# A change to a kernel

A Trainium2 kernel in Tile for eight cores. Each change is traced through the code before it is run; then its result is given, and at the end why.

## The inputs

From the reference program:

~~~python
D_MODEL = 1024
BATCH = 1
SEQ = 1024
DEPTH = 1
GRID_W = 64
CTX_LEN = 256
MIX_WIDTH = D_MODEL
POOL_WIDTH = MIX_WIDTH // 2
S5_WIDTH = MIX_WIDTH - POOL_WIDTH
POOL_WINDOWS = (2, 4, 8, 16)
N_POOL_GROUPS = len(POOL_WINDOWS)
POOL_CH = POOL_WIDTH // N_POOL_GROUPS
S5_GROUP = 16
S5_GROUPS = S5_WIDTH // S5_GROUP
S5_STATE = 64
D_FF = 2816
N_MOD = 9
EPS = 1e-6
DT_MIN = 1e-3
DT_MAX = 1e-1
kernel_name = "hybrid_pool_s5_macaron_dit_layer"
_drawn_inputs = setup_float32
def setup_float32(seed: int = 0) -> dict:
    key = jax.random.key(0)
    ks = jax.random.split(key, 24)
    f32 = jnp.float32
    D, F, G, P = D_MODEL, D_FF, S5_GROUPS, S5_STATE
    nrm = lambda k, shape, s: jax.random.normal(k, shape, f32) * s
    n_idx = jnp.arange(P, dtype=f32)
    log_dt = jax.random.uniform(ks[14], (DEPTH, 2, G), f32, math.log(DT_MIN), math.log(DT_MAX))
    return {
        "x": nrm(ks[0], (BATCH, SEQ, D), 1.0),
        "c": nrm(ks[1], (BATCH, D), 1.0),
        "ctx": nrm(ks[2], (BATCH, CTX_LEN, D), 1.0),
        "c_ctx": nrm(ks[3], (D,), 1.0),
        "norm_g": 1.0 + nrm(ks[4], (DEPTH, 3, D), 0.02),
        "w_ada": nrm(ks[5], (DEPTH, D, N_MOD * D), 0.5 * D ** -0.5),
        "b_ada": nrm(ks[6], (DEPTH, N_MOD * D), 0.01),
        "ffn_w1": nrm(ks[7], (DEPTH, 2, D, F), D ** -0.5),
        "ffn_w3": nrm(ks[8], (DEPTH, 2, D, F), D ** -0.5),
        "ffn_w2": nrm(ks[9], (DEPTH, 2, F, D), F ** -0.5),
        "w_in": nrm(ks[10], (DEPTH, D, MIX_WIDTH), D ** -0.5),
        "pool_w": nrm(ks[11], (DEPTH, N_POOL_GROUPS, POOL_CH, POOL_CH), POOL_CH ** -0.5),
        "pool_scale": 1.0 + nrm(ks[12], (DEPTH, POOL_WIDTH), 0.02),
        "s5_a_re": -0.5 + nrm(ks[13], (DEPTH, 2, G, P), 0.01),
        "s5_a_im": math.pi * n_idx + nrm(ks[15], (DEPTH, 2, G, P), 0.01),
        "s5_log_dt": log_dt,
        "s5_b_re": nrm(ks[16], (DEPTH, G, P, S5_GROUP), (2.0 * S5_GROUP) ** -0.5),
        "s5_b_im": nrm(ks[17], (DEPTH, G, P, S5_GROUP), (2.0 * S5_GROUP) ** -0.5),
        "s5_c_re": nrm(ks[18], (DEPTH, 2, G, S5_GROUP, P), (2.0 * P) ** -0.5),
        "s5_c_im": nrm(ks[19], (DEPTH, 2, G, S5_GROUP, P), (2.0 * P) ** -0.5),
        "s5_d": nrm(ks[20], (DEPTH, S5_WIDTH), 1.0),
        "s5_w_glu": nrm(ks[21], (DEPTH, S5_WIDTH, S5_WIDTH), S5_WIDTH ** -0.5),
        "w_out": nrm(ks[22], (DEPTH, MIX_WIDTH, D), MIX_WIDTH ** -0.5),
        "final_g": 1.0 + nrm(ks[23], (D,), 0.02),
    }
def setup_float32(seed=0):
    import zlib
    import numpy as np
    out = dict(_drawn_inputs(seed))
    spreads = {}
    factors = {'ctx': 64.0,
     'c_ctx': 64.0,
     'norm_g': 8.0,
     'b_ada': 5.814,
     'pool_scale': 70.92,
     's5_a_re': 64.0,
     's5_a_im': 51.872,
     's5_log_dt': 63.64,
     's5_b_re': 64.0,
     's5_b_im': 64.0,
     's5_c_re': 64.0,
     's5_c_im': 64.0,
     'final_g': 25.312,
     's5_d': 3.399,
     's5_w_glu': 4.553}
    for name, (base, spread) in spreads.items():
        noise = np.random.default_rng([zlib.crc32(name.encode()), seed]).standard_normal(out[name].shape)
        drawn = base * np.exp(spread * noise) if base else spread * noise
        out[name] = __import__('jax').numpy.asarray(drawn.astype(out[name].dtype))
    for name, factor in factors.items():
        out[name] = (out[name] * factor).astype(out[name].dtype)
    return out
def setup_inputs():
    return {k: jnp.asarray(v).astype(jnp.bfloat16) for k, v in setup_float32(0).items()}
~~~

## The kernel

This version passes the check below. Parts that the changes do not touch are left out, as marked.

~~~python
import math
import numpy as np
import ml_dtypes
from concourse import mybir
import concourse.bass as bass
from concourse.replica_groups import PhysicalAddress, get_dma_mask_from_physical, logical_to_physical_core_id
AF = mybir.ActivationFunctionType
ALU = mybir.AluOpType
AX = mybir.AxisListType
BF = mybir.dt.bfloat16
F32 = mybir.dt.float32
G = [list(range(8))]
ALL8 = ("core_a", "core_b", "hbm")
MAGIC = 12582912.0
TWO_PI = 6.283184
EPS = 1e-6
UP = [(0, 256), (256, 384), (640, 384), (1024, 384)]
DN = [(0, 2), (2, 3), (5, 3), (8, 3)]
def input_shard_spec():
    return {
        "x": (None, ALL8[:2], None),
        "ctx": (None, ALL8[:2], None),
# ... lines 23 to 37 left out
def _win(n, w):
    lo = w // 2
    hi = w - 1 - lo
    m = np.zeros((n, n))
    for t in range(n):
        a, b = max(t - lo, 0), min(t + hi + 1, n)
        m[t, a:b] = 1.0 / (b - a)
    return m
def _pool_table():
    t = np.zeros((4, 128, 192), np.float32)
    for k, w in enumerate((2, 4, 8, 16)):
        wr, wc = _win(16, w), _win(64, w)
        for p in range(128):
            for R in range(8):
                t[k, p, R * 16:R * 16 + 16] = wr[:, 2 * R + p // 64]
            t[k, p, 128:192] = wc[:, p % 64]
    return t.reshape(512, 192)
def _bc(ap, axis, n):
    ap = ap.unsqueeze(axis)
    shape = list(ap.shape)
    shape[axis] = n
    return ap.to_broadcast(shape)
def kernel(tc, ins, outs):
    nc = tc.nc
    out = outs[0]
    V, S, P, T = nc.vector, nc.scalar, nc.gpsimd, nc.tensor
    ET = mybir.EngineType
    def mask_to(src_phys, dst_phys):
        return get_dma_mask_from_physical(src_phys, dst_phys)
    def ppair(cc, out_ap, in_ap, sem):
        n = 0
        for arm in tc.SwitchCoreId([ET.Pool], n=128):
            me = arm.logical
            peer = me - me % 8 + ((me % 8) ^ 1)
            pp = logical_to_physical_core_id(peer, arm.node_id_4, trn_type="TRN2")
            pa = PhysicalAddress.from_phys(pp)
            mask = mask_to(arm.pa.phys, pp)
            n = bin(mask).count("1")
            cc.remote_dma(out_ap, in_ap, remote_sem=sem, pid=pa.pnc, routing_id=pa.rid, dma_engine_mask=mask)
        return n
    stream_no = [0]
    def stream():
        stream_no[0] += 1
        return "s%d" % stream_no[0]
    def pair_send(dst, src):
        with tc.collective(replica_groups=G, shared_outs=[dst], sems=1, stream=stream()) as cc:
            (recv,) = cc.sems
            n = ppair(cc, dst, src, recv)
            cc.wait_inc(recv, n, acquire=[dst])
    def all_gather(dst, src):
        with tc.collective(replica_groups=G, shared_outs=[dst], sems=1, stream=stream()) as cc:
            (recv,) = cc.sems
            cc.remote_dma_broadcast_einops(dst, src, remote_sem=recv, repeat="R p f -> S p R f")
            cc.wait_inc(recv, 16, acquire=[dst])
    def all_to_all(dst, src):
        with tc.collective(replica_groups=G, shared_outs=[dst], sems=1, stream=stream()) as cc:
            (recv,) = cc.sems
            cc.remote_dma_broadcast_einops(dst, src, remote_sem=recv, rearrange="R p S f -> S p R f")
            cc.wait_inc(recv, 16, acquire=[dst])
    ident_d = nc.inline_tensor(np.eye(128).astype(ml_dtypes.bfloat16), name="ident_c")
    pool_d = nc.inline_tensor(_pool_table(), name="pool_c")
    steps = np.concatenate([np.arange(17), np.arange(80)]).astype(np.float32)
    steps_d = nc.inline_tensor(np.tile(steps, (128, 1)), name="steps_c")
    with tc.sbuf_pool(name="sb", bufs=1) as sb, tc.psum_pool(name="ps", bufs=2) as ps, \
            tc.manual_schedule(engines={ET.PE, ET.Activation, ET.DVE, ET.SP}):
        def t_(shape, dt, name, tag=None):
            return sb.tile(shape, dt, name=name, tag=tag or name)
        cnt = [0]
        def p_(tag, shape=(128, 512), dt=F32):
            cnt[0] += 1
            return ps.tile(list(shape), dt, name="p%s%d" % (tag, cnt[0]), tag=tag)
        def act_set(n):
            S.preload_act_table_set(n)
        SILU, GELU = "silu_and_others", "gelu_apprx_tanh_and_others"
        def rsqrt_(o, i, e=EPS, eng=V):
            eng.tensor_scalar(out=o, in0=i, scalar1=e, scalar2=None, op0=ALU.add)
            P.tensor_tensor(out=o, in0=o, in1=mhalf[:].to_broadcast(list(o.shape)), op=ALU.pow)
        def dep(a, b):
            tc.add_manual_dep(a.ins, b.ins.name, mybir.DependencyInfo(mybir.DependencyClass.Sync, mybir.DependencyReason.DATA), reason="pace")
        wq = []
        def ld(o, i, after=None, depth=2):
            d = nc.sync.dma_start(out=o, in_=i)
            if len(wq) >= depth:
                dep(d, wq[-depth])
            if after is not None:
                dep(d, after)
            wq.append(d)
        def rows(ap, o, n):
            return ap.rearrange("(k p) f -> p k f", p=128)[:, o:o + n, :]
        def cols(ap, o, n):
            return ap.rearrange("(k p) f -> p k f", p=128)[:, :, o:o + n]
        def w2_slice(w2p, m):
            for i, (o, n) in enumerate(DN[:len(w2p)]):
                if o <= m < o + n:
                    return w2p[i][:, m - o, :]
        act_set(SILU)
        ident = t_([128, 128], BF, "ident")
        vecs = t_([100, 128], BF, "vecs")
        vec2 = t_([68, 128], BF, "vec2")
# ... lines 137 to 140 left out
        x_ctx = t_([64, 1024], BF, "x_ctx")
        steps_t = t_([128, 97], F32, "steps_t")
        ptab = t_([128, 192], F32, "ptab")
        b_re = t_([128, 2, 16], BF, "b_re")
# ... lines 145 to 150 left out
        D = nc.sync.dma_start
# ... lines 152 to 157 left out
        S.dma_start(out=x_own[:], in_=ins["x"][0, bass.ds(ja * 128, 128), :])
        S.dma_start(out=x_oth[:], in_=ins["x"][0, bass.ds((1 - ja) * 128, 128), :])
        pid = nc.sync.partition_id()
        jj = pid % 2
        D(out=x_ctx[0:32, :], in_=ins["ctx"][0, bass.ds(jj * 32, 32), :])
        D(out=x_ctx[32:64, :], in_=ins["ctx"][0, bass.ds((1 - jj) * 32, 32), :])
        D(out=vecs[0:72, :], in_=ins["b_ada"][0].rearrange("(r p) -> r p", p=128))
        D(out=vecs[72:96, :], in_=ins["norm_g"][0].rearrange("a (r p) -> (a r) p", p=128))
        D(out=vecs[96:100, :], in_=ins["pool_scale"][0].rearrange("(r p) -> r p", p=128))
        P.memset(vec2[:], 0.0)
        D(out=vec2[0:4, :], in_=ins["s5_a_re"][0].rearrange("d (q g) p -> (d q) (g p)", g=2))
        D(out=vec2[4:8, :], in_=ins["s5_a_im"][0].rearrange("d (q g) p -> (d q) (g p)", g=2))
        D(out=vec2[32:34, 0:32], in_=ins["s5_d"][0].rearrange("(a c) -> a c", a=2))
        D(out=vec2[64:68, 0:2], in_=ins["s5_log_dt"][0].rearrange("d (q g) -> (d q) g", g=2))
        def late_small():
            D(out=steps_t[:], in_=steps_d[:, :])
            D(out=b_re[:], in_=ins["s5_b_re"][0].rearrange("(q g) p c -> (g p) q c", g=2))
            D(out=b_im[:], in_=ins["s5_b_im"][0].rearrange("(q g) p c -> (g p) q c", g=2))
            yield
            for ri, nm in enumerate(("s5_c_re", "s5_c_im")):
                for h in range(4):
                    r0 = ri * 64 + h * 16
                    D(out=crow[r0:r0 + 16, :].rearrange("c (g p) -> c g p", g=2),
                      in_=ins[nm][0, h // 2, 2 * (h % 2):2 * (h % 2) + 2].rearrange("g c p -> c g p"))
                    if h % 2:
                        yield
            D(out=ptab[:], in_=pool_d[bass.ds((pid // 2) * 128, 128), :])
        Xt = t_([128, 2, 2, 2, 16, 2, 16], BF, "Xt")
        Yt = t_([128, 2, 2, 2, 17, 2, 16], BF, "Yt")
        P.memset(Xt[:], 0.0)
        P.memset(Yt[:], 0.0)
        halfpi = t_([128, 1], F32, "halfpi")
        ones = t_([128, 128], BF, "ones")
        ss = t_([128, 3], F32, "ss")
        V.memset(halfpi[:], math.pi / 2)
        V.memset(ones[:], 1.0 / 1024)
        V.memset(ss[:], 1.0)
        enat = t_([128, 17], F32, "enat")
        V.memset(enat[:], math.e)
        mhalf = t_([128, 1], F32, "mhalf")
        V.memset(mhalf[:], -0.5)
        sc = t_([128, 2], BF, "sc")
        S.activation(out=sc[:], in_=ccol[:], func=AF.Silu)
        vt = t_([128, 114], F32, "vt")
        mod = t_([128, 72, 2], F32, "mod")
        red, parts = [], []
        def ada_part(c0, n, nm):
            pp = p_("c", (128, n, 2))
            for i in range(n):
                T.matmul(pp[:, i, :], wada[:, (c0 + i) * 128:(c0 + i + 1) * 128], sc[:], start=True, stop=True)
            part = t_([128, n * 2], F32, "part" + nm)
            parts.append(V.tensor_copy(part[:], pp[:].rearrange("p a b -> p (a b)")))
            every = t_([128, 8, n * 2], F32, "every" + nm)
            all_gather(every[:], part[:])
            def fin():
                red.append(V.tensor_reduce(out=mod[:, c0:c0 + n, :].rearrange("p a b -> p (a b)"), in_=every[:].rearrange("p r x -> p x r"), axis=AX.X, op=ALU.add))
                V.tensor_add(mod[:, c0:c0 + n, :], mod[:, c0:c0 + n, :], _bc(vt[:, c0:c0 + n], 2, 2))
            return fin
        fin1 = ada_part(0, 16, "1")
        ld(wA[0][:], cols(ins["ffn_w1"][0, 0], *UP[0]), parts[0])
        ld(wB[0][:], cols(ins["ffn_w3"][0, 0], *UP[0]))
        junk = t_([128, 1024], BF, "junk")
        junk2 = t_([128, 1024], BF, "junk2")
        rs = t_([128, 3], F32, "rs")
        S.activation(out=junk[:], in_=x_own[:], func=AF.Square, scale=1.0 / 32, accum_out=ss[:, 0:1])
        rsqrt_(rs[:, 0:1], ss[:, 0:1], eng=P)
        V.scalar_tensor_tensor(out=junk2[:], in0=x_oth[:], scalar=1.0 / 1024, in1=x_oth[:], op0=ALU.mult, op1=ALU.mult, accum_out=ss[:, 1:2])
        rsqrt_(rs[:, 1:2], ss[:, 1:2], eng=P)
        S.activation(out=junk[0:64, :], in_=x_ctx[:], func=AF.Square, scale=1.0 / 32, accum_out=ss[0:64, 2:3])
        P.tensor_scalar(out=rs[0:64, 2:3], in0=ss[0:64, 2:3], scalar1=EPS, scalar2=None, op0=ALU.add)
        P.tensor_tensor(out=rs[0:64, 2:3], in0=rs[0:64, 2:3], in1=mhalf[0:64, :], op=ALU.pow)
        xn_own = t_([128, 1024], BF, "xn_own")
        xn_oth = t_([128, 1024], BF, "xn_oth")
# ... lines 231 to 237 left out
        V.tensor_scalar(out=xn_own[:], in0=x_own[:], scalar1=rs[:, 0:1], scalar2=None, op0=ALU.mult)
        V.tensor_scalar(out=xn_oth[:], in0=x_oth[:], scalar1=rs[:, 1:2], scalar2=None, op0=ALU.mult)
        V.tensor_scalar(out=xn_ctx[:], in0=x_ctx[:], scalar1=rs[0:64, 2:3], scalar2=None, op0=ALU.mult)
# ... lines 241 to 267 left out
        A1 = t_([128, 8, 2], F32, "A1")
        V.scalar_tensor_tensor(out=A1[:], in0=mod[:, 8:16, :], scalar=1.0, in1=_bc(vt[:, 72:80], 2, 2), op0=ALU.add, op1=ALU.mult)
        hT = t_([128, 8, 320], BF, "hT")
        for k in range(8):
# ... lines 272 to 274 left out
            for o, i, x in ((lat_o, lat_i, 0), (ctx_o, ctx_i, 1)):
                if k in (1, 3, 6):
                    S.activation(out=o, in_=i, func=AF.Identity, scale=A1[:, k, x:x + 1], bias=mod[:, k, x:x + 1])
                else:
                    V.tensor_scalar(out=o, in0=i, scalar1=A1[:, k, x:x + 1], scalar2=mod[:, k, x:x + 1], op0=ALU.mult, op1=ALU.add)
        xT = t_([128, 8, 160], F32, "xT")
        BT = t_([128, 2, 2, 2, 4, 128], BF, "BT")
# ... lines 282 to 287 left out
        dg = t_([128, 2, 128], BF, "dg")
        def xs_(ri, d, q, a, n):
            return Xt[:, ri, d, q, a:a + n].rearrange("p t g c -> p (t g c)")
        def ys_(ri, d, q, a, n):
            return Yt[:, ri, d, q, a:a + n].rearrange("p t g c -> p (t g c)")
        def s5_tables():
            for q in range(1, 4):
                V.tensor_copy(vec2[32:34, 32 * q:32 * q + 32], vec2[32:34, 0:32])
            ldc = t_([68, 2], BF, "ldc")
            V.tensor_copy(ldc[64:68, :], vec2[64:68, 0:2])
            V.tensor_copy(vec2[64:68, :].rearrange("r (g p) -> r g p", g=2), _bc(ldc[64:68, :], 2, 64))
            yield
            v2_ps = p_("d", (128, 68), BF)
            T.transpose(v2_ps[:], vec2[:], ident[0:68, 0:68])
            V.tensor_copy(vt[:, 100:108], v2_ps[:, 0:8])
            V.tensor_copy(vt[:, 108:110], v2_ps[:, 32:34])
            V.tensor_copy(vt[:, 110:114], v2_ps[:, 64:68])
            S.copy(xT[:, :, 0:128], tr_own[:])
            S.copy(xT[:, :, 128:160], tr_ctx[:])
            dt = t_([128, 4], F32, "dt")
            P.tensor_tensor(out=dt[:], in0=enat[:, 0:4], in1=vt[:, 110:114], op=ALU.pow)
            ar, ai = vt[:, 100:104], vt[:, 104:108]
            rho = t_([128, 4], F32, "rho")
            V.tensor_mul(rho[:], ar, dt[:])
            en = t_([128, 4, 17], F32, "en")
            V.tensor_tensor(out=en[:], in0=_bc(rho[:], 2, 17), in1=_bc(steps_t[:, 0:17], 1, 4), op=ALU.mult)
            P.tensor_tensor(out=en[:], in0=_bc(enat[:], 1, 4), in1=en[:], op=ALU.pow)
            un = t_([128, 4], F32, "un")
            V.scalar_tensor_tensor(out=un[:], in0=ai, scalar=1.0 / (2 * math.pi), in1=dt[:], op0=ALU.mult, op1=ALU.mult)
            rnd = t_([128, 4], F32, "rnd")
            def frac(u, r):
                V.tensor_scalar(out=r, in0=u, scalar1=MAGIC, scalar2=MAGIC, op0=ALU.add, op1=ALU.subtract)
                V.tensor_sub(u, u, r)
            frac(un[:], rnd[:])
            phi = t_([128, 4], F32, "phi")
            V.tensor_scalar(out=phi[:], in0=un[:], scalar1=16.0, scalar2=None, op0=ALU.mult)
            frac(phi[:], rnd[:])
            yield
            ang = t_([128, 4, 97], F32, "ang", "xn_own")
            r2 = t_([128, 4, 97], F32, "r2", "xn_oth")
            V.tensor_tensor(out=ang[:, :, 0:17], in0=_bc(un[:], 2, 17), in1=_bc(steps_t[:, 0:17], 1, 4), op=ALU.mult)
            V.tensor_tensor(out=ang[:, :, 17:97], in0=_bc(phi[:], 2, 80), in1=_bc(steps_t[:, 17:97], 1, 4), op=ALU.mult)
            frac(ang[:], r2[:])
            sn = t_([128, 4, 97], F32, "sn", "xn_ctx")
            S.activation(out=sn[:], in_=ang[:], func=AF.Sin, scale=TWO_PI)
            V.scalar_tensor_tensor(out=r2[:], in0=ang[:], scalar=-1.0, in1=ang[:], op0=ALU.mult, op1=ALU.max)
            cs = t_([128, 4, 97], F32, "cs", "junk2")
            S.activation(out=cs[:], in_=r2[:], func=AF.Sin, scale=-TWO_PI, bias=halfpi[:])
            yield
            pr = t_([128, 4, 17], F32, "pr")
            pi = t_([128, 4, 17], F32, "pi")
            V.tensor_mul(pr[:], en[:], cs[:, :, 0:17])
            V.tensor_mul(pi[:], en[:], sn[:, :, 0:17])
            den = t_([128, 4], F32, "den")
            d2 = t_([128, 4], F32, "d2")
            nr = t_([128, 4], F32, "nr")
            cr = t_([128, 4], F32, "cr")
            ci = t_([128, 4], F32, "ci")
            V.tensor_mul(den[:], ar, ar)
            V.tensor_mul(d2[:], ai, ai)
            V.tensor_add(den[:], den[:], d2[:])
            V.reciprocal(out=den[:], in_=den[:])
            V.tensor_scalar(out=nr[:], in0=pr[:, :, 1], scalar1=-1.0, scalar2=None, op0=ALU.add)
            ni = pi[:, :, 1]
            V.tensor_mul(cr[:], nr[:], ar)
            V.tensor_mul(d2[:], ni, ai)
            V.tensor_add(cr[:], cr[:], d2[:])
            V.tensor_mul(cr[:], cr[:], den[:])
            V.tensor_mul(ci[:], ni, ar)
            V.tensor_mul(d2[:], nr[:], ai)
            V.tensor_sub(ci[:], ci[:], d2[:])
            V.tensor_mul(ci[:], ci[:], den[:])
            bb = t_([128, 2, 2, 2, 16], F32, "bb")
            tb = t_([128, 2, 16], F32, "tb")
            for d in range(2):
                crd = _bc(cr[:, 2 * d:2 * d + 2], 2, 16)
                cid = _bc(ci[:, 2 * d:2 * d + 2], 2, 16)
                V.tensor_mul(bb[:, 0, d], b_re[:], crd)
                V.tensor_mul(tb[:], b_im[:], cid)
# ... lines 367 to 371 left out
            def outer(dst, dst_ri, d, pw_r, pw_i, v_r, v_i, n, op):
                e = (dst_ri + 2 * d) % 2
                t1 = t_([128, 2, 17, 16], F32, "t1_%d%d%d" % (n, d, dst_ri), ("x_own", "t1b")[e])
                t2 = t_([128, 2, 17, 16], F32, "t2_%d%d%d" % (n, d, dst_ri), ("x_oth", "t2b")[e])
                V.tensor_tensor(out=t1[:, :, 0:n, :], in0=_bc(pw_r, 3, 16), in1=_bc(v_r, 2, n), op=ALU.mult)
                V.tensor_tensor(out=t2[:, :, 0:n, :], in0=_bc(pw_i, 3, 16), in1=_bc(v_i, 2, n), op=ALU.mult)
                for g, eng in ((1, P), (0, V)):
                    h = slice(64 * g, 64 * g + 64)
                    for q in range(2):
                        eng.tensor_tensor(out=dst[h, dst_ri, d, q, :, g, :], in0=t1[h, q, 0:n, :], in1=t2[h, q, 0:n, :], op=op)
            for d in range(2):
                dd = slice(2 * d, 2 * d + 2)
                xr = pr[:, dd, 15::-1] if d == 0 else pr[:, dd, 0:16]
                xi = pi[:, dd, 15::-1] if d == 0 else pi[:, dd, 0:16]
                outer(Xt, 0, d, xr, xi, bb[:, 0, d], bb[:, 1, d], 16, ALU.subtract)
                yield
                outer(Xt, 1, d, xr, xi, bb[:, 1, d], bb[:, 0, d], 16, ALU.add)
                yield
            cT_ps = p_("c", (128, 128), BF)
# ... lines 391 to 397 left out
            V.tensor_scalar(out=rsn[:, 1], in0=sn[:, :, 17:97], scalar1=-1.0, scalar2=None, op0=ALU.mult)
            V.tensor_copy(coef[:], _bc(en[:, :, 16], 2, 80))
            V.memset(coef[:, :, 0:1], 0.0)
            for q in range(2):
                V.tensor_scalar(out=dg[:, q, :], in0=ident[:], scalar1=vt[:, 108 + q:109 + q], scalar2=None, op0=ALU.mult)
            yield
            for d in range(2):
                dd = slice(2 * d, 2 * d + 2)
                yr = pr[:, dd, 0:17] if d == 0 else pr[:, dd, 16::-1]
                yi = pi[:, dd, 0:17] if d == 0 else pi[:, dd, 16::-1]
                outer(Yt, 0, d, yr, yi, cT[:, 0, d], cT[:, 1, d], 17, ALU.subtract)
                yield
                outer(Yt, 1, d, yr, yi, cTi[:, d], cTn[:, d], 17, ALU.add)
                yield
        def s5_bt(d, q):
            bp = p_("c", (128, 8, 128), BF)
            for ri in range(2):
                for s in range(4):
                    T.transpose(bp[:, ri * 4 + s, :], Xt[:, ri, d, q, 4 * s:4 * s + 4].rearrange("p t g c -> p (t g c)"), ident[:])
            S.copy(BT[:, d, q].rearrange("p r s m -> p (r s) m"), bp[:])
        def s5_m(q):
# ... lines 419 to 432 left out
        def pool_tables():
            for R in range(8):
                for h in range(2):
                    P.tensor_tensor(out=w2_slice(pt, R)[:, 512 * h:512 * h + 512].rearrange("p (r c) -> p r c", c=64),
                                        in0=_bc(ptab[:, R * 16 + 8 * h:R * 16 + 8 * h + 8], 2, 64), in1=_bc(ptab[:, 128:192], 1, 8), op=ALU.mult)
        tabs = s5_tables()
        next(tabs)
        def up(w1p, w3p, rhs, n, act, cb=None, hold=None):
            for i, (o, wd) in enumerate(UP):
                for mm in range(wd // 128):
# ... lines 443 to 445 left out
                    for k in range(8):
                        T.matmul(p1[:, 0:n], w1p[i][:, k, mm * 128:(mm + 1) * 128], rhs[:, k, :], start=(k == 0), stop=(k == 7))
                    for k in range(8):
                        T.matmul(p3[:, 0:n], w3p[i][:, k, mm * 128:(mm + 1) * 128], rhs[:, k, :], start=(k == 0), stop=(k == 7))
                    sg = sb.tile([128, 320], BF, name="sg%d" % cnt[0], tag="sg%d" % (m % 2))
                    S.activation(out=sg[:, 0:n], in_=p1[:, 0:n], func=AF.Silu)
                    mi = V.tensor_mul(act[:, m, :], sg[:, 0:n], p3[:, 0:n])
                    if hold is not None:
                        hold.append(mi)
                    if cb:
                        cb(m)
        fin2 = []
        def cb(m):
            next(tabs, 1)
            if m in (6, 7):
                s5_bt(0, m - 6)
            if m in (9, 10):
                s5_bt(1, m - 9)
            if m == 9:
                fin2.append(ada_part(16, 56, "2"))
        act1 = t_([128, 11, 320], BF, "act1", "act")
        up(wA, wB, hT[:], 320, act1[:], cb)
        for _ in tabs:
            pass
        pool_tables()
        act_set(GELU)
        wout = [t_([128, n, 1024], BF, "wout%d" % i, "wB%d" % i) for i, (o, n) in enumerate(DN[:3])]
        wglu = t_([128, 4, 512], BF, "wglu", "wB3")
        w3b = [t_([128, 8, n], BF, "w3b%d" % i, "wA%d" % i) for i, (o, n) in enumerate(UP)]
        poolw = t_([128, 4, 128], BF, "poolw")
        fgb = t_([128, 1024], BF, "fgb")
        win = t_([128, 8, 1024], BF, "win", "wada")
        for o, n in DN[:3]:
            ld(win[:, o:o + n, :], rows(ins["w_in"][0], o, n))
        ld(poolw[:], ins["pool_w"][0].rearrange("k c d -> c k d"))
        ld(fgb[:], ins["final_g"][0:1024].partition_broadcast(128))
        for i in range(3):
            ld(wout[i][:], rows(ins["w_out"][0], *DN[i]))
        ld(wglu[:], ins["s5_w_glu"][0].rearrange("(k p) f -> p k f", p=128))
        for i in range(4):
            ld(w3b[i][:], cols(ins["ffn_w3"][0, 1], *UP[i]))
        GR = [(0, 3), (3, 3), (6, 2)]
        snd = t_([128, 8, 160], BF, "snd")
        rcv = t_([128, 8, 160], BF, "rcv", "every2")
        A2 = t_([128, 8, 2], F32, "A2")
        A3 = t_([128, 8], F32, "A3")
        g1 = t_([128, 8, 2], F32, "g1")
        g3 = t_([128, 8], F32, "g3")
        xs = t_([128, 8, 162], BF, "xs")
        xa2 = t_([128, 8, 129], BF, "xa2", "xn_oth")
        gb = t_([128, 16], BF, "gb")
        gbc = t_([128, 1024], BF, "gbc")
        g5bc = t_([128, 1024], BF, "g5bc", "xn_ctx")
        for gi, (o, n) in enumerate(GR):
# ... lines 500 to 504 left out
            if gi == 0:
                fin2[0]()
                V.tensor_scalar(out=g1[:], in0=mod[:, 16:24, :], scalar1=0.5, scalar2=None, op0=ALU.mult)
                V.scalar_tensor_tensor(out=A2[:], in0=mod[:, 32:40, :], scalar=1.0, in1=_bc(vt[:, 80:88], 2, 2), op0=ALU.add, op1=ALU.mult)
                V.scalar_tensor_tensor(out=A3[:], in0=mod[:, 56:64, 0], scalar=1.0, in1=vt[:, 88:96], op0=ALU.add, op1=ALU.mult)
                V.tensor_scalar(out=g3[:], in0=mod[:, 64:72, 0], scalar1=0.5, scalar2=None, op0=ALU.mult)
# ... lines 511 to 518 left out
        for gt in range(2):
            for h in range(2):
                gp = p_("c")
                for k in range(4):
                    T.matmul(gp[:, 128 * k:128 * k + 128], gb[:, 8 * gt + 4 * h + k:8 * gt + 4 * h + k + 1].to_broadcast([128, 128]), ident[:], start=(k == 0), stop=(k == 3))
                S.copy((g5bc, gbc)[gt][:, 512 * h:512 * h + 512], gp[:])
        x1 = t_([128, 8, 160], F32, "x1", "hT")
        sq = t_([128, 8, 160], BF, "sq")
        wi = [p_("a", (128, 3, 162)), p_("a", (128, 3, 162)), p_("b", (128, 3, 162))]
        sp = p_("b", (128, 160))
        def w_in_step(k):
            for sl in range(8):
                o = wi[sl // 3]
                T.matmul(o[0:64, sl % 3, :], win[:, k, 512 + sl * 64:512 + sl * 64 + 64], xs[:, k, :], start=(k == 0 and sl % 3 == 0), stop=(k == 7 and sl in (2, 5, 7)), tile_position=(0, 0))
                T.matmul(o[64:128, sl % 3, :], win[:, k, sl * 64:sl * 64 + 64], xs[:, k, :], start=(k == 0 and sl % 3 == 0), stop=(k == 7 and sl in (2, 5, 7)), tile_position=(0, 64))
        LC = ((0, 128, 0), (128, 160, 1))
# ... lines 535 to 537 left out
        for k in range(8):
            for a, b, x in LC:
                V.scalar_tensor_tensor(out=xT[:, k, a:b], in0=rcv[:, k, a:b], scalar=g1[:, k, x:x + 1], in1=xT[:, k, a:b], op0=ALU.mult, op1=ALU.add)
                S.activation(out=xA[:, k % 2, a:b], in_=xT[:, k, a:b], func=AF.Copy, scale=A2[:, k, x:x + 1])
            pd = p_("cd"[k % 2], (128, 160))
            for m in range(11):
                T.matmul(pd[:], w2_slice(w2a, m)[:, k * 128:(k + 1) * 128], act1[:, m, 0:160], start=(m == 0), stop=(m == 10))
            def mk_x1():
                for a, b, x in LC:
                    V.scalar_tensor_tensor(out=x1[:, k, a:b], in0=pd[:, a:b], scalar=g1[:, k, x:x + 1], in1=xT[:, k, a:b], op0=ALU.mult, op1=ALU.add)
            if k == 7:
                mk_x1()
            for a, b, x in LC:
                V.scalar_tensor_tensor(out=xs[:, k, a:b], in0=pd[:, a:b], scalar=gA[:, k, x:x + 1], in1=xA[:, k % 2, a:b], op0=ALU.mult, op1=ALU.add)
            if k < 7:
                mk_x1()
            S.activation(out=sq[:, k, :], in_=x1[:, k, :], func=AF.Square)
            if k >= 1:
                w_in_step(k - 1)
        for k in range(8):
            T.matmul(sp[:], ones[:], sq[:, k, :], start=(k == 0), stop=(k == 7))
        w_in_step(7)
        w1b = [t_([128, 8, n], BF, "w1b%d" % i, "wC%d" % i) for i, (o, n) in enumerate(UP)]
        rbc = t_([128, 162], F32, "rbc")
        V.memset(rbc[:, 160:162], 1.0)
        rsqrt_(rbc[:, 0:160], sp[:])
        pay = t_([128, 8, 162], BF, "pay", "snd")
        for i, (o, n) in enumerate(GR):
            V.tensor_tensor(out=pay[:, o:o + n, :], in0=wi[i][:, 0:n, :], in1=_bc(rbc[:], 1, n), op=ALU.mult)
        rx = t_([128, 8, 162], BF, "rx", "every2")
        all_to_all(rx[:], pay[:])
        s5_m(0)
        s5_m(1)
        nid = t_([128, 128], BF, "nid")
        V.tensor_scalar(out=nid[:], in0=ident[:], scalar1=-1.0, scalar2=None, op0=ALU.mult)
        idh = t_([128, 128], BF, "idh")
        V.tensor_scalar(out=idh[:], in0=ident[:], scalar1=0.5, scalar2=None, op0=ALU.mult)
        for k in range(4):
            V.tensor_mul(w2_slice(wout, k), w2_slice(wout, k), g5bc[:])
        mixb = t_([128, 3328], BF, "mixb", "act")
        u4 = mixb[:, 0:768].rearrange("p (a b) -> p a b", a=2)
        prx = mixb[:, 768:1280].rearrange("p (a b) -> p a b", a=8)
        ry_t = mixb[:, 1280:1792].rearrange("p (a b) -> p a b", a=8)
        yz = mixb[:, 1792:2816].rearrange("p (a b) -> p a b", a=8)
        st = mixb[:, 2816:3328].rearrange("p (r a b) -> p r a b", r=2, a=4)
        ub = t_([128, 2, 2], F32, "ub")
        ups = [p_("a"), p_("a")]
        for q in range(2):
            for qq in range(4):
                T.matmul(ups[q][32 * qq:32 * qq + 32, 0:320], ident[0:64, q * 32:q * 32 + 32], rx[0:64, :, qq:160:4], start=True, stop=True, tile_position=(0, 32 * qq))
            for qq in range(4):
                T.matmul(ups[q][32 * qq:32 * qq + 32, 320:322], ident[0:64, q * 32:q * 32 + 32], rx[0:64, 0, 160:162], start=True, stop=True, tile_position=(0, 32 * qq))
        ubc = [V.tensor_copy(ub[:, q, :], ups[q][:, 320:322]) for q in range(2)]
        for q in range(2):
# ... lines 592 to 594 left out
            else:
                S.activation(out=u4[:, q, 64:320].rearrange("p (r m) -> p r m", m=32), in_=uv[:, :, 0:32], func=AF.Identity, bias=ub[:, q, 0:1])
            V.tensor_scalar(out=u4[:, q, 0:64].rearrange("p (r m) -> p r m", m=8), in0=uv[:, :, 32:40], scalar1=ub[:, q, 1:2], scalar2=None, op0=ALU.add)
        for q in range(2):
# ... lines 599 to 633 left out
        for d in range(2):
# ... lines 635 to 637 left out
            cf = coef[:, dd, :].rearrange("p a b -> p (a b)")
            cc_ = _bc(rc[:, dd, :], 1, 2)
            V.tensor_mul(pa1[:], w[:], cc_)
            V.tensor_mul(pb1[:], w[:, 1::-1], rsn[:, :, dd, :])
# ... lines 642 to 657 left out
        for q in range(2):
            S.activation(out=yg[:, :, q, :], in_=y[q][:].rearrange("p (s m) -> p s m", m=32), func=AF.Gelu_apprx_tanh)
        late = t_([128, 3, 512], BF, "late", "Yt")
        ry = ry_t.rearrange("p r (a m) -> p r a m", a=2)
        all_to_all(ry_t, yg[:].rearrange("p r a m -> p r (a m)"))
# ... lines 663 to 673 left out
        def wo(k, dc):
            return w2_slice(wout, k)[:, dc * 128:(dc + 1) * 128]
        for dc in range(8):
            T.matmul(mix[dc // 2][:, dc % 2, :], ident[:], x1b[:, dc, :], start=(dc % 2 == 0), stop=False)
        for dc in range(8):
            for k in range(4):
                T.matmul(mix[dc // 2][:, dc % 2, :], wo(k, dc), yz[:, k, :], start=False, stop=False)
        yh_ps = p_("a", (128, 4, 128))
        ryv = ry.rearrange("p (j r) a m -> p r a j m", r=2)
        for qq in range(4):
            for r2 in range(2):
                for q in range(2):
                    b0 = (r2 * 2 + q) * 32
                    T.matmul(yh_ps[b0:b0 + 32, :, qq:128:4], idh[:, 32 * qq:32 * qq + 32], ryv[:, r2, q], start=True, stop=True, tile_position=(0, b0))
        V.tensor_copy(yh[:, 0:2], yh_ps[:, 0:2])
        yhc = S.copy(yh[:, 2:4], yh_ps[:, 2:4])
        ld(w1b[3][:], cols(ins["ffn_w1"][0, 1], *UP[3]), yhc)
        for i in range(2):
            ld(w2b[i][:], rows(ins["ffn_w2"][0, 1], *DN[i]))
        gl = [p_("b", (128, 2, 128)), p_("b", (128, 2, 128))]
        for j in range(4):
            for k in range(4):
                T.matmul(gl[j // 2][:, j % 2, :], wglu[:, k, j * 128:(j + 1) * 128], yh[:, k, :], start=(k == 0), stop=(k == 3))
            if j % 2:
                jj2 = slice(j - 1, j + 1)
                S.activation(out=th[:, jj2], in_=gl[j // 2][:], func=AF.Tanh)
                V.scalar_tensor_tensor(out=yz[:, 4 + j - 1:4 + j + 1, :], in0=th[:, jj2], scalar=1.0, in1=yh[:, jj2], op0=ALU.add, op1=ALU.mult)
        act_set(SILU)
        x2b = t_([128, 8, 128], BF, "x2b", "xn_own")
        for dc in range(8):
            for k in range(4, 8):
                T.matmul(mix[dc // 2][:, dc % 2, :], wo(k, dc), yz[:, k, :], start=False, stop=(k == 7 and dc % 2 == 1))
            if dc % 2:
                for k in (dc - 1, dc):
                    V.tensor_scalar(out=xa2[:, k, 0:128], in0=mix[k // 2][:, k % 2, :], scalar1=A3[:, k:k + 1], scalar2=None, op0=ALU.mult)
                S.activation(out=sq[:, dc - 1:dc + 1, 0:128], in_=mix[dc // 2][:], func=AF.Square)
        for i in range(4):
            V.tensor_copy(x2b[:, 2 * i:2 * i + 2, :], mix[i][:])
        rb2 = t_([128, 129], F32, "rb2")
        rbo = t_([128, 129], F32, "rbo")
        V.memset(rb2[:, 128:129], 1.0)
        xa2o = t_([128, 8, 129], BF, "xa2o", "xn_ctx")
        def rstd2():
            sp2 = p_("a", (128, 128))
            for k in range(8):
                T.matmul(sp2[:], ones[:], sq[:, k, 0:128], start=(k == 0), stop=(k == 7))
            rsqrt_(rb2[:, 0:128], sp2[:])
            with tc.collective(replica_groups=G, shared_outs=[xa2o[:], rbo[:]], sems=2, stream=stream()) as cc:
                sa, sbm = cc.sems
                n = ppair(cc, xa2o[:], xa2[:], sa)
                cc.wait_inc(sa, n, acquire=[xa2o[:]])
                n = ppair(cc, rbo[:], rb2[:], sbm)
                cc.wait_inc(sbm, n, acquire=[rbo[:]])
        fin = t_([128, 2, 7, 512], BF, "fin", "wada")
        P.memset(fin[:], 0.0)
        act2 = t_([128, 2, 11, 128], BF, "act2", "act")
        xb = t_([128, 2048], F32, "xb", "BT")
        xtail = t_([128, 2, 512], F32, "xtail", "Xt")
        for i in range(5):
            P.tensor_mul(w2_slice(w2b, i), w2_slice(w2b, i), gbc[:])
        hold = []
        def up2(rhs, rb, act, mid=None, cb=None):
            for i, (o, wd) in enumerate(UP):
                for mm in range(wd // 128):
                    m = o // 128 + mm
                    p1 = p_("a")
                    p3 = p_("b")
                    for k in range(8):
                        T.matmul(p1[:, 0:129], w1b[i][:, k, mm * 128:(mm + 1) * 128], rhs[:, k, :], start=(k == 0), stop=(k == 7))
                    if m == 0 and mid:
                        mid()
                    for k in range(8):
                        T.matmul(p3[:, 0:129], w3b[i][:, k, mm * 128:(mm + 1) * 128], rhs[:, k, :], start=(k == 0), stop=(k == 7))
                    sg = sb.tile([128, 320], BF, name="sg%d" % cnt[0], tag="sg%d" % (m % 2))
                    at = xb[:, 258 * (m % 2):258 * (m % 2) + 129]
                    ut = xb[:, 258 * (m % 2) + 129:258 * (m % 2) + 258]
                    V.tensor_mul(at, p1[:, 0:129], rb)
                    S.activation(out=sg[:, 0:128], in_=at[:, 0:128], func=AF.Silu, bias=at[:, 128:129])
                    V.tensor_mul(ut, p3[:, 0:129], rb)
                    hold.append(V.scalar_tensor_tensor(out=act[:, m, :], in0=ut[:, 0:128], scalar=ut[:, 128:129], in1=sg[:, 0:128], op0=ALU.add, op1=ALU.mult))
                    if cb:
                        cb(m)
        def cb3(m):
            if m == 0:
                for i in range(2, 4):
                    ld(w2b[i][:], rows(ins["ffn_w2"][0, 1], *DN[i]), hold[11])
                for i in (9, 10):
                    P.tensor_mul(w2_slice(w2b, i), w2_slice(w2b, i), gbc[:])
            if m in (5, 6, 7, 8):
                V.tensor_mul(w2_slice(w2b, m), w2_slice(w2b, m), gbc[:])
        up2(xa2[:], rb2[:], act2[:, 0], rstd2)
        up2(xa2o[:], rbo[:], act2[:, 1], None, cb3)
        snd2 = t_([128, 1024], BF, "snd2", "x_oth")
        rcv2 = t_([128, 1024], BF, "rcv2", "x_ctx")
        for h in range(2):
            pd = p_("c")
            for m in range(11):
                T.matmul(pd[:], act2[:, 1, m, :], w2_slice(w2b, m)[:, 512 * h:512 * h + 512], start=(m == 0), stop=(m == 10))
            if h:
                S.copy(snd2[:, 512:1024], pd[:])
            else:
                V.tensor_copy(snd2[:, 0:512], pd[:])
        pair_send(rcv2[:], snd2[:])
        s3 = t_([128, 2], F32, "s3")
        e3 = t_([128, 1], F32, "e3")
        jk2 = xb[:, 1024:2048]
        for h in range(2):
            hs = slice(512 * h, 512 * h + 512)
            pd = p_("d")
            for m in range(11):
                T.matmul(pd[:], act2[:, 0, m, :], w2_slice(w2b, m)[:, hs], start=(m == 0), stop=False)
            for k in range(4):
                T.matmul(pd[:, 128 * k:128 * k + 128], x2b[:, 4 * h + k, :], ident[:], start=False, stop=False)
            T.matmul(pd[:], ident[:], rcv2[:, hs], start=False, stop=True)
            S.activation(out=jk2[:, hs], in_=pd[:], func=AF.Square, scale=1.0 / 32, accum_out=s3[:, h:h + 1])
            V.tensor_mul(xtail[:, h], pd[:], fgb[:, hs])
            if h == 0:
                V.tensor_scalar(out=e3[:], in0=s3[:, 0:1], scalar1=EPS, scalar2=None, op0=ALU.add)
        ms = t_([128, 1], F32, "ms")
        rsqrt_(ms[:], s3[:, 1:2], e3[:])
        o_t = t_([128, 1024], BF, "o_t", "x_own")
        V.tensor_scalar(out=o_t[:, 0:512], in0=xtail[:, 0], scalar1=ms[:, 0:1], scalar2=None, op0=ALU.mult)
        S.activation(out=o_t[:, 512:1024], in_=xtail[:, 1], func=AF.Copy, scale=ms[:, 0:1])
        with tc.collective(replica_groups=G, shared_outs=[fin[:]], sems=2, stream=stream()) as cc:
            sems = cc.sems
            for arm in tc.SwitchCoreId([mybir.EngineType.Pool], n=128):
                me = arm.logical
                rank = me % 8
                if rank:
                    pp = logical_to_physical_core_id(me - rank, arm.node_id_4, trn_type="TRN2")
                    pa = PhysicalAddress.from_phys(pp)
                    mask = get_dma_mask_from_physical(arm.pa.phys, pp)
                    for h in range(2):
                        hs = slice(512 * h, 512 * h + 512)
                        cc.remote_dma(fin[:, h, rank - 1, :], o_t[:, hs], remote_sem=sems[h], pid=pa.pnc, routing_id=pa.rid, dma_engine_mask=mask)
                else:
                    cc.wait_entry_barrier(synchronizes=[fin[:]])
                    for h in range(2):
                        n = 0
                        for o in range(1, 8):
                            src = logical_to_physical_core_id(me + o, arm.node_id_4, trn_type="TRN2")
                            n += bin(get_dma_mask_from_physical(src, arm.pa.phys)).count("1")
                        cc.wait_inc(sems[h], n, acquire=[fin[:, h]])
        for h in range(2):
            hs = slice(512 * h, 512 * h + 512)
            nc.sync.dma_start(out=out[0, 0:128, hs], in_=o_t[:, hs])
        for h in range(2):
            hs = slice(512 * h, 512 * h + 512)
            nc.sync.dma_start(out=out[0, 128:1024, hs].rearrange("(r p) d -> p r d", p=128), in_=fin[:, h])
~~~

## The check

Each version is built for the chip and then run in the instruction-level simulator with its race detector on. The run must end, and the outputs must be finite and agree with the reference within bounds. A version can fail by a data race, a semaphore race, a deadlock, NaN or inf, wrong values, a read of memory that it has not written, or a refusal by the build. The simulator fills memory that was never written with NaN and refuses most reads of bytes that still belong to an earlier tile. Tile gives a tile its slot at its first write; tiles of one tag take their slots in the order in which the code first writes them, while other ready work may be reordered; a deadlock over slots is found when the kernel is built.

## Change 1, to the kernel above

~~~diff
--- before.py
+++ after.py
@@ -108,7 +108,7 @@
             return ps.tile(list(shape), dt, name="p%s%d" % (tag, cnt[0]), tag=tag)
         def act_set(n):
             S.preload_act_table_set(n)
-        SILU, GELU = "silu_and_others", "gelu_apprx_tanh_and_others"
+        LNEXP, SILU, GELU = "natural_log_exp_and_others", "silu_and_others", "gelu_apprx_tanh_and_others"
         def rsqrt_(o, i, e=EPS, eng=V):
             eng.tensor_scalar(out=o, in0=i, scalar1=e, scalar2=None, op0=ALU.add)
             P.tensor_tensor(out=o, in0=o, in1=mhalf[:].to_broadcast(list(o.shape)), op=ALU.pow)
@@ -184,14 +184,16 @@
             D(out=ptab[:], in_=pool_d[bass.ds((pid // 2) * 128, 128), :])
         Xt = t_([128, 2, 2, 2, 16, 2, 16], BF, "Xt")
         Yt = t_([128, 2, 2, 2, 17, 2, 16], BF, "Yt")
-        P.memset(Xt[:], 0.0)
-        P.memset(Yt[:], 0.0)
+        V.memset(Xt[:], 0.0)
+        V.memset(Yt[:], 0.0)
         halfpi = t_([128, 1], F32, "halfpi")
         ones = t_([128, 128], BF, "ones")
         ss = t_([128, 3], F32, "ss")
         V.memset(halfpi[:], math.pi / 2)
         V.memset(ones[:], 1.0 / 1024)
         V.memset(ss[:], 1.0)
+        eps = t_([128, 1], F32, "eps")
+        V.memset(eps[:], EPS)
         enat = t_([128, 17], F32, "enat")
         V.memset(enat[:], math.e)
         mhalf = t_([128, 1], F32, "mhalf")
@@ -310,8 +312,8 @@
             rho = t_([128, 4], F32, "rho")
             V.tensor_mul(rho[:], ar, dt[:])
             en = t_([128, 4, 17], F32, "en")
-            V.tensor_tensor(out=en[:], in0=_bc(rho[:], 2, 17), in1=_bc(steps_t[:, 0:17], 1, 4), op=ALU.mult)
-            P.tensor_tensor(out=en[:], in0=_bc(enat[:], 1, 4), in1=en[:], op=ALU.pow)
+            V.memset(en[:, :, 0], 1.0)
+            P.tensor_tensor(out=en[:, :, 1], in0=enat[:, 0:4], in1=rho[:], op=ALU.pow)
             un = t_([128, 4], F32, "un")
             V.scalar_tensor_tensor(out=un[:], in0=ai, scalar=1.0 / (2 * math.pi), in1=dt[:], op0=ALU.mult, op1=ALU.mult)
             rnd = t_([128, 4], F32, "rnd")
@@ -319,6 +321,8 @@
                 V.tensor_scalar(out=r, in0=u, scalar1=MAGIC, scalar2=MAGIC, op0=ALU.add, op1=ALU.subtract)
                 V.tensor_sub(u, u, r)
             frac(un[:], rnd[:])
+            def en_pow(n):
+                V.tensor_tensor(out=en[:, :, n + 1:2 * n + 1], in0=en[:, :, 1:n + 1], in1=en[:, :, n:n + 1].to_broadcast([128, 4, n]), op=ALU.mult)
             phi = t_([128, 4], F32, "phi")
             V.tensor_scalar(out=phi[:], in0=un[:], scalar1=16.0, scalar2=None, op0=ALU.mult)
             frac(phi[:], rnd[:])
@@ -327,13 +331,17 @@
             r2 = t_([128, 4, 97], F32, "r2", "xn_oth")
             V.tensor_tensor(out=ang[:, :, 0:17], in0=_bc(un[:], 2, 17), in1=_bc(steps_t[:, 0:17], 1, 4), op=ALU.mult)
             V.tensor_tensor(out=ang[:, :, 17:97], in0=_bc(phi[:], 2, 80), in1=_bc(steps_t[:, 17:97], 1, 4), op=ALU.mult)
+            en_pow(1)
             frac(ang[:], r2[:])
+            en_pow(2)
             sn = t_([128, 4, 97], F32, "sn", "xn_ctx")
             S.activation(out=sn[:], in_=ang[:], func=AF.Sin, scale=TWO_PI)
             V.scalar_tensor_tensor(out=r2[:], in0=ang[:], scalar=-1.0, in1=ang[:], op0=ALU.mult, op1=ALU.max)
             cs = t_([128, 4, 97], F32, "cs", "junk2")
             S.activation(out=cs[:], in_=r2[:], func=AF.Sin, scale=-TWO_PI, bias=halfpi[:])
             yield
+            en_pow(4)
+            en_pow(8)
             pr = t_([128, 4, 17], F32, "pr")
             pi = t_([128, 4, 17], F32, "pi")
             V.tensor_mul(pr[:], en[:], cs[:, :, 0:17])
@@ -468,7 +476,7 @@
         for _ in tabs:
             pass
         pool_tables()
-        act_set(GELU)
+        act_set(LNEXP)
         wout = [t_([128, n, 1024], BF, "wout%d" % i, "wB%d" % i) for i, (o, n) in enumerate(DN[:3])]
         wglu = t_([128, 4, 512], BF, "wglu", "wB3")
         w3b = [t_([128, 8, n], BF, "w3b%d" % i, "wA%d" % i) for i, (o, n) in enumerate(UP)]
@@ -560,7 +568,9 @@
         w1b = [t_([128, 8, n], BF, "w1b%d" % i, "wC%d" % i) for i, (o, n) in enumerate(UP)]
         rbc = t_([128, 162], F32, "rbc")
         V.memset(rbc[:, 160:162], 1.0)
-        rsqrt_(rbc[:, 0:160], sp[:])
+        S.activation(out=rbc[:, 0:160], in_=sp[:], func=AF.Ln, bias=eps[:])
+        S.activation(out=rbc[:, 0:160], in_=rbc[:, 0:160], func=AF.Exp, scale=-0.5)
+        act_set(GELU)
         pay = t_([128, 8, 162], BF, "pay", "snd")
         for i, (o, n) in enumerate(GR):
             V.tensor_tensor(out=pay[:, o:o + n, :], in0=wi[i][:, 0:n, :], in1=_bc(rbc[:], 1, n), op=ALU.mult)
@@ -698,7 +708,7 @@
                 jj2 = slice(j - 1, j + 1)
                 S.activation(out=th[:, jj2], in_=gl[j // 2][:], func=AF.Tanh)
                 V.scalar_tensor_tensor(out=yz[:, 4 + j - 1:4 + j + 1, :], in0=th[:, jj2], scalar=1.0, in1=yh[:, jj2], op0=ALU.add, op1=ALU.mult)
-        act_set(SILU)
+        act_set(LNEXP)
         x2b = t_([128, 8, 128], BF, "x2b", "xn_own")
         for dc in range(8):
             for k in range(4, 8):
@@ -717,7 +727,9 @@
             sp2 = p_("a", (128, 128))
             for k in range(8):
                 T.matmul(sp2[:], ones[:], sq[:, k, 0:128], start=(k == 0), stop=(k == 7))
-            rsqrt_(rb2[:, 0:128], sp2[:])
+            S.activation(out=rb2[:, 0:128], in_=sp2[:], func=AF.Ln, bias=eps[:])
+            S.activation(out=rb2[:, 0:128], in_=rb2[:, 0:128], func=AF.Exp, scale=-0.5)
+            act_set(SILU)
             with tc.collective(replica_groups=G, shared_outs=[xa2o[:], rbo[:]], sems=2, stream=stream()) as cc:
                 sa, sbm = cc.sems
                 n = ppair(cc, xa2o[:], xa2[:], sa)
@@ -725,7 +737,6 @@
                 n = ppair(cc, rbo[:], rb2[:], sbm)
                 cc.wait_inc(sbm, n, acquire=[rbo[:]])
         fin = t_([128, 2, 7, 512], BF, "fin", "wada")
-        P.memset(fin[:], 0.0)
         act2 = t_([128, 2, 11, 128], BF, "act2", "act")
         xb = t_([128, 2048], F32, "xb", "BT")
         xtail = t_([128, 2, 512], F32, "xtail", "Xt")
@@ -759,10 +770,13 @@
                     ld(w2b[i][:], rows(ins["ffn_w2"][0, 1], *DN[i]), hold[11])
                 for i in (9, 10):
                     P.tensor_mul(w2_slice(w2b, i), w2_slice(w2b, i), gbc[:])
+            if m == 1:
+                P.memset(fin[:], 0.0)
             if m in (5, 6, 7, 8):
                 V.tensor_mul(w2_slice(w2b, m), w2_slice(w2b, m), gbc[:])
         up2(xa2[:], rb2[:], act2[:, 0], rstd2)
         up2(xa2o[:], rbo[:], act2[:, 1], None, cb3)
+        act_set(LNEXP)
         snd2 = t_([128, 1024], BF, "snd2", "x_oth")
         rcv2 = t_([128, 1024], BF, "rcv2", "x_ctx")
         for h in range(2):
@@ -790,7 +804,8 @@
             if h == 0:
                 V.tensor_scalar(out=e3[:], in0=s3[:, 0:1], scalar1=EPS, scalar2=None, op0=ALU.add)
         ms = t_([128, 1], F32, "ms")
-        rsqrt_(ms[:], s3[:, 1:2], e3[:])
+        S.activation(out=ms[:], in_=s3[:, 1:2], func=AF.Ln, bias=e3[:])
+        S.activation(out=ms[:], in_=ms[:], func=AF.Exp, scale=-0.5)
         o_t = t_([128, 1024], BF, "o_t", "x_own")
         V.tensor_scalar(out=o_t[:, 0:512], in0=xtail[:, 0], scalar1=ms[:, 0:1], scalar2=None, op0=ALU.mult)
         S.activation(out=o_t[:, 512:1024], in_=xtail[:, 1], func=AF.Copy, scale=ms[:, 0:1])
~~~

### Trace

1. The diff, hunk by hunk.
 - a. Adds the name `LNEXP`, a table-set string.
 - b. `Xt` and `Yt` memsets move from GpSimd to VectorE. A new tile `eps`, [128,1] F32, own tag, is filled with `EPS`.
 - c. `en` [128,4,17] is no longer a full pow. Column 0 gets a memset and column 1 a pow.
 - d. `en_pow(n)` is defined, writing columns n+1..2n.
 - e. `en_pow(1)`, `(2)`, `(4)`, `(8)` are issued.
 - f. The set preloaded after `pool_tables()` becomes `LNEXP`.
 - g. `rbc[:, 0:160]` comes from Ln and Exp on ScalarE reading PSUM `sp` (tag "b"), then `act_set(GELU)`.
 - h. After the Tanh block, `act_set(LNEXP)` replaces `SILU`.
 - i. `rb2[:, 0:128]` comes from Ln and Exp on `sp2` (tag "a"), then `act_set(SILU)`.
 - j. `P.memset(fin[:], 0.0)` moves from before `act2` into `cb3` at m == 1. Tag "wada".
 - k. `act_set(LNEXP)` after the second `up2`.
 - l. `ms` comes from Ln with bias `e3`, then Exp.

2. Hunk a. `LNEXP` is bound in `kernel` before any use, and `act_set` only passes it to `S.preload_act_table_set`. The Trainium skill's page "ScalarE: Activation LUTs" lists `natural_log_exp_and_others` as holding both exp and ln, so the name and its purpose agree.

3. Hunk b. Could a later writer of `Xt` or `Yt` run before the VectorE memset? The `outer` lines write `dst[h, dst_ri, d, q, :, g, :]`, on `P` for g=1 and on `V` for g=0. Partitions 0-63 get g=0 and partitions 64-127 get g=1; the other halves keep the zeros. The memset precedes them in the code, and Tile adds the semaphore for the overlapping write from GpSimd and for the one on VectorE. `Xt` has 4096 elements and `Yt` 4352, bf16, both in SBUF, where VectorE may write. These are the first instructions on those tags, so no slot wait stands ahead of the DVE queue. Closed.

4. The `eps` tile is a few bytes; no space sum is needed. It is written by `V.memset(eps[:], EPS)` over all 128 partitions, long before `bias=eps[:]`. A [128,1] pointer operand in F32 is legal for ACTIVATE.

5. Hunks c to e: is every column of `en` written before it is read? `V.memset(en[:, :, 0], 1.0)` gives column 0. `P.tensor_tensor(out=en[:, :, 1], in0=enat[:, 0:4], in1=rho[:], op=ALU.pow)` gives column 1; all three shapes are [128,4], all in SBUF, so GpSimd can reach them.
 - n=1: out 2:3, in0 1:2, in1 column 1. e^(2rho).
 - n=2: out 3:5, in0 1:3, in1 column 2. Powers 3, 4.
 - n=4: out 5:9, in0 1:5, in1 column 4. Powers 5..8.
 - n=8: out 9:17, in0 1:9, in1 column 8. Powers 9..16.
 Columns 0..16 are complete, and no output overlaps its input.

6. Are the readers after the last trip? `V.tensor_mul(pr[:], en[:], cs[:, :, 0:17])` follows `en_pow(8)` in code, and `coef` reads `en[:, :, 16]` later still. The left-out lines inside `s5_tables` shown as 367 to 371 and 391 to 397 come after `en_pow(8)` as well. Closed on order.

7. Do the values agree? The old result was e^(rho·step) for steps 0..16, from `np.arange(17)`. Repeated multiplication gives the same up to fp32 rounding. With the inputs, `s5_log_dt` is between about -6.9·63.64 = -440 and -2.3·63.64 = -147, so `dt` underflows to 0 in fp32. `rho` is then a zero and column 1 is 1. All powers are 1; no inf or NaN arises from the new products.

8. The cross-engine dependence: VectorE writes `rho`, GpSimd writes column 1, VectorE reads it in `en_pow(1)`. Between the pow and `en_pow(1)` the DVE queue holds `un`, `frac`, `phi` and `ang`, none of which the pow needs beyond `rho`. GpSimd can complete, so the in-order DVE queue cannot stall on itself. The tags "xn_own" and "xn_oth" used by `ang` and `r2` are untouched.

9. Hunks f and g. `sp` holds the mean of squares from the `ones` (1/1024) matmuls. Ln(sp + eps), then Exp(-0.5·): (sp+eps)^-0.5, equal to the removed add and pow. `rbc[:, 160:162]` is still written by `V.memset`, so `_bc(rbc[:], 1, n)` reads only written columns. The input is strictly positive, so Ln is finite. The skill measures exp at up to 165 ULP, about 2e-5 relative, well under the bf16 rounding of `pay`.

10. Does ScalarE meet a PSUM bank conflict on `sp`? It reads after the stop matmul of `sp`. `w_in_step(7)` then writes `wi`, which are other live tiles and so other banks. Tile orders same-bank pairs of two engines within a tile. The old VectorE reader is gone; the slot's next owner of "b" now waits on the ScalarE read instead. ScalarE order: last `sq` Square, Ln, Exp, set load, later activations. Ln waits on PE, whose `sp` matmuls need `sq`, earlier on ScalarE. No cycle.

11. Table sets in between: from `act_set(LNEXP)` to Ln the printed ScalarE work is Copy and Square. The skill's activation page says cheap functions such as copy and identity are filler in every set. Then `act_set(GELU)` precedes the Gelu and the printed Tanh. The lines around 500 and 535 are left out but unchanged.

12. Hunks h and i. After Tanh come `act_set(LNEXP)`, Squares on `sq`, then `rstd2` inside the first `up2` at m == 0. "a" has two slots: `p1` for m=0 takes one, `sp2` the other. PE continues with `p3` (tag "b"). VectorE `at` multiplication needs `rb`, which waits on Exp. ScalarE issues Ln, Exp, set load, then Silu for m=0, which waits on `at`. The chain is PE, ScalarE, VectorE, ScalarE; no instruction waits on a later one. `p1` for m=1 waits for the Ln read of `sp2`, which completes. Column 128 of `rb2` is memset by VectorE, disjoint from 0:128, and the `ppair` of `rb2` follows both writers in code.

13. Hunk j. Is `fin` written before the last collective and the output DMAs? `cb3` runs in the second `up2`, once with m == 1, before the collective with `shared_outs=[fin[:]]`. Could a remote write land before the memset? The collective covers `fin` as a shared output, and rank 0 has `cc.wait_entry_barrier(synchronizes=[fin[:]])`; the memset is still an earlier access of the same tile in program order. Nothing between its old and new places reads `fin`, so nothing sees unwritten bytes.

14. Slot for "wada": the previous owner `win` is last read by `w_in_step(7)`, far earlier. GpSimd work near it is the multiplication of `w2_slice(w2b, i)` for 9 and 10, which waits for loads paced by `hold[11]`. That entry is index 11, the first append of the second `up2`, already issued before `cb(0)`. Neither it nor the memset waits on the later pair send, so no cycle forms.

15. Hunks k and l. `e3` = s3[:,0] + EPS, by VectorE at h == 0. Ln's input is `s3[:, 1:2]`, biased by `e3`: the full mean square plus EPS. Both Squares carry scale 1/32, so each accumulation is sum/1024. Exp(-0.5·) gives the old `ms`. ScalarE waits for VectorE's `e3`, which depends only on the h = 0 accumulation. After `act_set(LNEXP)`, only Copy, Square, Ln, Exp and Copy remain; the last Silu is before it. Consistent.

16. `mhalf` and `enat` remain for the early pow lines; `rsqrt_` keeps its early calls with `eng=P`. No name is lost.

17. Weighing: no step leaves a fault. The riskiest new access is the read of `en` columns 2..16 now built by doubling, closed by `en_pow(8)` writing 9:17 before `V.tensor_mul(pr[:], en[:], ...)`; the moved `fin` memset is second, closed by its place ahead of the final collective. The forecast is a pass, with residual doubt over the left-out ScalarE lines and the builder's table handling.

Verdict before the run: it passes the check (chance of passing: 88 in 100).

### Result

The version passed the check.

## Why change 1 passed

A near version read memory that it had not written, or went out of bounds:

~~~text
concourse.bass_interp.WorkerFailure: Worker process crashed during simulation: 3 (exit code 1), 4 (exit code 1), 5 (exit code 1)
Worker 3 raised RuntimeError: Attempt to read data for sbuf tensor fin_2075 (id: 173) accessed memory that's potentially conflicting with
- win_846 (line 104, id: 125)
(The other workers' errors are in this exception's `raised`, and on stderr.)
~~~

From that version to this one:

~~~diff
--- before.py
+++ after.py
@@ -771,4 +771,6 @@
                 for i in (9, 10):
                     P.tensor_mul(w2_slice(w2b, i), w2_slice(w2b, i), gbc[:])
+            if m == 1:
+                P.memset(fin[:], 0.0)
             if m in (5, 6, 7, 8):
                 V.tensor_mul(w2_slice(w2b, m), w2_slice(w2b, m), gbc[:])
~~~

The easiest place to break is the moved `P.memset(fin[:], 0.0)`. `fin` takes tag "wada", whose earlier tile is `win`. In the last collective the sends into `fin` target only the core at `me - rank`, which is rank 0 of the group; cores with nonzero `rank` take the sending branch and receive nothing. Yet the closing loop, `in_=fin[:, h]`, stands outside the switch and runs on every core. On the seven cores of rank 1 to 7 the memset is therefore the only write to `fin`.

The near version differs only by lacking the two lines `if m == 1:` and `P.memset(fin[:], 0.0)`. Its workers 3, 4 and 5 stopped; the one error printed, worker 3's, is a read of `fin` conflicting with `win`. The message names the tiles, not the instruction; the output DMA of the closing loop is the only line that reads the local `fin`.

In the passing version `cb3` reaches m == 1 once, after `win`'s last reader `w_in_step(7)` and before the collective and the DMAs, so all seven cores read zeros, and on rank 0 the seven peers' sends overwrite the zeros before its output DMAs. The deciding rule, that most reads of bytes that still belong to an earlier tile are refused, comes from the stated check, and the message shows it for `fin`. The rest also holds: the four `en_pow` calls fill columns 2 to 16 before `pr` reads them, and Ln then Exp replaces the pow with the same value up to the error of the activation tables.

On a chip. No chip run of this version is shown, and a pass in the simulator leaves that open.

The trace in hindsight. The forecast was right. Step 13 decided it, only in part: it asks whether `fin` is written before the last collective and finds the moved memset early enough, but treats the remote writes as the other concern and never says that ranks 1 to 7 get none and still read `fin` in the closing loop. Step 17 ranks this memset second, behind `en`, although the near version failed there.

Step 8's list of the DVE queue between the pow and `en_pow(1)` is incomplete: a `yield` lies between them, so a `V.tensor_mul(act[:, m, :], ...)` of `up` stands there too; it does not wait on `en`, so no cycle forms. Step 6 judged the left-out lines of `s5_tables` only by their place; step 11 left unseen ScalarE lines open, and the pass settles that doubt for the simulator only. Steps 3, 5, 7 and 14 recount correctly: 4096 and 4352 elements, columns 0 to 16, `hold[11]` as the first append of the second `up2`.

To carry over. When a memset of a receive tile is moved or dropped, list for each core of the group who writes the tile and who reads it: a core that receives nothing but still runs an unconditional output DMA depends on that memset alone.
